# A change to a kernel

A Trainium2 kernel in Tile for eight cores. Each change is traced through the code before it is run; then its result is given, and at the end why.

## The inputs

From the reference program:

~~~python
D_MODEL = 1024
BATCH = 1
SEQ = 512
DEPTH = 1
N_Q_HEADS = 16
N_KV_HEADS = 4
HEAD_DIM = 64
WINDOW = 128
ATTN_BLOCK = WINDOW
SSD_EXPAND = 2
D_INNER = SSD_EXPAND * D_MODEL
SSD_HEAD_DIM = 64
N_SSD_HEADS = D_INNER // SSD_HEAD_DIM
N_SSD_GROUPS = 4
D_STATE = 128
SSD_CONV = 4
CHUNK = 128
D_FF = 2816
FFN_CONV = 3
EPS = 1e-5
NEG = -1e30
Q_DIM = N_Q_HEADS * HEAD_DIM
KV_DIM = N_KV_HEADS * HEAD_DIM
BC_DIM = N_SSD_GROUPS * D_STATE
XBC_DIM = D_INNER + 2 * BC_DIM
IN_SPLITS = (Q_DIM, KV_DIM, KV_DIM, D_INNER, XBC_DIM, N_SSD_HEADS, D_MODEL, D_MODEL)
IN_DIM = sum(IN_SPLITS)
kernel_name = "hybrid_swa_sink_ssd_convffn"
_drawn_inputs = setup_float32
def setup_float32(seed: int = 0) -> dict:
    key = jax.random.key(0)
    ks = jax.random.split(key, 24)
    f32 = jnp.float32
    nrm = lambda k, shape, scale: jax.random.normal(k, shape, f32) * scale
    dt0 = jnp.exp(jax.random.uniform(ks[9], (DEPTH, N_SSD_HEADS), f32,
                                     jnp.log(0.001), jnp.log(0.1)))
    return {
        "x": nrm(ks[0], (BATCH, SEQ, D_MODEL), 1.0),
        "norm1_w": 1.0 + nrm(ks[1], (DEPTH, D_MODEL), 0.02),
        "w_in": nrm(ks[2], (DEPTH, D_MODEL, IN_DIM), D_MODEL ** -0.5),
        "b_gate": nrm(ks[3], (DEPTH, 2 * D_MODEL), 0.02),
        "attn_sinks": nrm(ks[4], (DEPTH, N_Q_HEADS), 0.5),
        "w_attn_o": nrm(ks[5], (DEPTH, Q_DIM, D_MODEL), Q_DIM ** -0.5),
        "ssd_conv_w": nrm(ks[6], (DEPTH, SSD_CONV, XBC_DIM), SSD_CONV ** -0.5),
        "ssd_conv_b": nrm(ks[7], (DEPTH, XBC_DIM), 0.02),
        "dt_bias": dt0 + jnp.log(-jnp.expm1(-dt0)),
        "a_log": jnp.log(jax.random.uniform(ks[10], (DEPTH, N_SSD_HEADS), f32, 1.0, 16.0)),
        "d_skip": 1.0 + nrm(ks[11], (DEPTH, N_SSD_HEADS), 0.02),
        "ssd_norm_w": 1.0 + nrm(ks[12], (DEPTH, D_INNER), 0.02),
        "w_ssd_o": nrm(ks[13], (DEPTH, D_INNER, D_MODEL), D_INNER ** -0.5),
        "w_out": nrm(ks[14], (DEPTH, D_MODEL, D_MODEL), D_MODEL ** -0.5),
        "norm2_w": 1.0 + nrm(ks[15], (DEPTH, D_MODEL), 0.02),
        "w_up": nrm(ks[16], (DEPTH, D_MODEL, 2 * D_FF), D_MODEL ** -0.5),
        "ffn_conv_w": nrm(ks[17], (DEPTH, FFN_CONV, 2 * D_FF), FFN_CONV ** -0.5),
        "ffn_conv_b": nrm(ks[18], (DEPTH, 2 * D_FF), 0.02),
        "w_down": nrm(ks[19], (DEPTH, D_FF, D_MODEL), D_FF ** -0.5),
        "final_norm_w": 1.0 + nrm(ks[20], (D_MODEL,), 0.02),
    }
def setup_float32(seed=0):
    import zlib
    import numpy as np
    out = dict(_drawn_inputs(seed))
    spreads = {}
    factors = {'norm1_w': 3.161,
     'b_gate': 8.0,
     'attn_sinks': 28.496,
     'ssd_conv_b': 3.838,
     'd_skip': 62.704,
     'ssd_norm_w': 5.556,
     'norm2_w': 4.27,
     'ffn_conv_b': 4.311,
     'final_norm_w': 8.709}
    for name, (base, spread) in spreads.items():
        noise = np.random.default_rng([zlib.crc32(name.encode()), seed]).standard_normal(out[name].shape)
        drawn = base * np.exp(spread * noise) if base else spread * noise
        out[name] = __import__('jax').numpy.asarray(drawn.astype(out[name].dtype))
    for name, factor in factors.items():
        out[name] = (out[name] * factor).astype(out[name].dtype)
    return out
def setup_inputs():
    return {k: jnp.asarray(v).astype(jnp.bfloat16) for k, v in setup_float32(0).items()}
~~~

## The kernel

This version passes the check below.

~~~python
import numpy as np
import ml_dtypes
import concourse.bass as bass
from concourse import mybir
F32 = mybir.dt.float32
BF = mybir.dt.bfloat16
I32 = mybir.dt.int32
AF = mybir.ActivationFunctionType
ALU = mybir.AluOpType
AX = mybir.AxisListType
S = 512
D = 1024
EPS = 1e-5
NEG = -1e30
QOFF, KOFF, VOFF, ZOFF, XOFF = 0, 1024, 1280, 1536, 3584
BOFF, COFF, DTOFF, GAOFF, GSOFF = 5632, 6144, 6656, 6688, 7712
DFF = 2816
FT = ((0, 128), (128, 128), (256, 96))
NP = 2
PW = S // NP
CPP = PW // 128
def input_shard_spec():
    return {}
CA, CB, CS = 768, 788, 794
TABW = 802
def _table():
    i = np.arange(128)
    t = np.zeros((8, 128, TABW), np.float64)
    t[:, :, 0:128] = np.eye(128)
    t[:, :, 128:256] = i[:, None] <= i[None, :]
    t[:, :, 256:384] = i[:, None] > i[None, :]
    t[:, :, 384:512] = 1.0
    t[:, :, 512:640] = np.where(i[None, :] > i[:, None], 0.0, NEG)
    t[:, :, 640:768] = np.where(i[None, :] <= i[:, None], 0.0, NEG)
    for c in range(8):
        tiles = [2 * c, 2 * c + 1, 16 + 4 * (c % 2) + c // 2]
        for u, tl in enumerate(tiles):
            for tap in range(4):
                t[c, tap * 24 + tl, CA + 4 * u + tap] = 1.0
            t[c, 96 + tl, CA + 16 + u] = 1.0
        t[c, c, CB] = 0.5
        t[c, 8 + c, CB + 1] = 0.5
        t[c, 16 + 2 * c, CB + 2] = 1.0
        t[c, 17 + 2 * c, CB + 3] = 1.0
        t[c, 32 + c, CB + 4] = 0.5
        for r in range(8):
            t[c, :, CS + r] = 1.0 if r // 2 == c // 2 else 0.0
    return t.astype(ml_dtypes.bfloat16)
def kernel(tc, ins, outs):
    nc = tc.nc
    pid = nc.partition_id()
    kv = pid // 2
    G = [list(range(8))]
    id_d = nc.inline_tensor(np.eye(128).astype(ml_dtypes.bfloat16), name="own_id")
    tab_d = nc.inline_tensor(_table(), name="own_tab")
    from contextlib import ExitStack
    with ExitStack() as es:
        sb = es.enter_context(tc.sbuf_pool(name="sb", bufs=1))
        wk = es.enter_context(tc.sbuf_pool(name="wk", bufs=2))
        ps = es.enter_context(tc.psum_pool(name="ps", bufs=3))
        es.enter_context(tc.manual_schedule())
        _n = [0]
        def T(shape, dt=BF, name=None):
            _n[0] += 1
            return sb.tile(shape, dt, name=name or f"t{_n[0]}")
        def W(shape, dt, tag, bufs=2):
            _n[0] += 1
            return wk.tile(shape, dt, name=f"w{_n[0]}", tag=tag, bufs=bufs)
        def P(tag="A"):
            _n[0] += 1
            return ps.tile([128, 512], F32, name=f"p{_n[0]}", tag=tag, bufs={"A": 3, "B": 3, "C": 2}[tag])
        w_in = ins["w_in"][0].rearrange("(k p) c -> p k c", p=128)
        x_sb = T([128, 4, 1024], name="x_sb")
        x_r = ins["x"][0].rearrange("(a p) c -> p a c", p=128)
        cst = T([128, TABW], name="cst")
        ident, low, up, ones = (cst[:, 128 * i:128 * (i + 1)] for i in range(4))
        msk = cst[:, 512:768]
        sel = cst[:, CS:CS + 8]
        wq = T([128, 8, 128], name="wq")
        wkk = T([128, 8, 2, 64], name="wkk")
        wvdt = T([128, 8, 68], name="wvdt")
        wxs = T([128, 8, 256], name="wxs")
        wbc = T([128, 8, 128], name="wbc")
        wz = T([128, 8, 256], name="wz")
        wg = T([128, 8, 2, 128], name="wg")
        xo_sb = T([128, 4, 128], name="xo_sb")
        wao = T([128, 8, 128], name="wao")
        wso = T([128, 16, 128], name="wso")
        wout = T([128, 8, 128], name="wout")
        wu = T([128, 8, 2, 352], name="wu")
        wu_r = ins["w_up"][0].rearrange("(k p) c -> p k c", p=128)
        wd = [T([m, 8, 128], name=f"wd{i}") for i, (o, m) in enumerate(FT)]
        wd_r = ins["w_down"][0].rearrange("(r q) c -> q r c", q=352)
        my = bass.ds(pid * 128, 128)
        def ld(dst, src):
            nc.sync.dma_start(out=dst, in_=src)
        def ldv(dst, src):
            nc.gpsimd.dma_start(out=dst, in_=src)
        vecN = T([8, 128], name="vecN")
        vecA = T([120, 128], name="vecA")
        vecB = T([40, 128], name="vecB")
        vecF = T([8, 352], name="vecF")
        row = T([128, 16], name="row")
        fwb = T([128, 128], name="fwb")
        ld(x_sb[:, 0, :], x_r[:, 0, :])
        ld(x_sb[:, 1, :], x_r[:, 1, :])
        ld(cst[:, 0:128], id_d[:, :])
        ld(x_sb[:, 2, :], x_r[:, 2, :])
        ld(x_sb[:, 3, :], x_r[:, 3, :])
        ld(wvdt[:, :, 0:64], w_in[:, :, bass.ds(kv * 64 + VOFF, 64)])
        ld(wvdt[:, :, 64:68], w_in[:, :, bass.ds(pid * 4 + DTOFF, 4)])
        ld(cst[:, 128:TABW], tab_d[bass.ds(pid, 1), :, 128:TABW].rearrange("o p r -> (o p) r"))
        ld(wq[:], w_in[:, :, my])
        ldv(vecN[:], ins["norm1_w"][0].rearrange("(k p) -> k p", p=128))
        ldv(vecA[0:96, :], ins["ssd_conv_w"][0].rearrange("t (k p) -> (t k) p", p=128))
        ldv(vecA[96:120, :], ins["ssd_conv_b"][0].rearrange("(k p) -> k p", p=128))
        ld(row[:, 0:4], ins["dt_bias"][:, bass.ds(pid * 4, 4)].broadcast_to([128, 4]))
        ld(row[:, 4:8], ins["a_log"][:, bass.ds(pid * 4, 4)].broadcast_to([128, 4]))
        ld(row[:, 8:12], ins["d_skip"][:, bass.ds(pid * 4, 4)].broadcast_to([128, 4]))
        ld(row[:, 12:14], ins["attn_sinks"][:, bass.ds(pid * 2, 2)].broadcast_to([128, 2]))
        ld(wkk[:, :, 0, :], w_in[:, :, bass.ds(kv * 64 + KOFF, 64)])
        ld(wbc[:], w_in[:, :, bass.ds((pid % 2) * (COFF - BOFF) + kv * 128 + BOFF, 128)])
        ld(wxs[:], w_in[:, :, bass.ds(pid * 256 + XOFF, 256)])
        ld(wz[:], w_in[:, :, bass.ds(pid * 256 + ZOFF, 256)])
        ld(wg[:, :, 0, :], w_in[:, :, bass.ds(pid * 128 + GAOFF, 128)])
        ld(wg[:, :, 1, :], w_in[:, :, bass.ds(pid * 128 + GSOFF, 128)])
        ld(wao[:], ins["w_attn_o"][0].rearrange("(k p) c -> p k c", p=128)[:, :, my])
        ld(xo_sb[:], x_r[:, :, my])
        ld(wso[:], ins["w_ssd_o"][0].rearrange("(k p) c -> p k c", p=128)[:, :, my])
        ldv(vecF[0:6, :], ins["ffn_conv_w"][0].rearrange("t (v c) -> (t v) c", v=2)[:, bass.ds(pid * 352, 352)])
        ldv(vecF[6:8, :], ins["ffn_conv_b"].rearrange("o (v c) -> (o v) c", v=2)[:, bass.ds(pid * 352, 352)])
        ldv(vecB[0:16, :], ins["b_gate"][0].rearrange("(k p) -> k p", p=128))
        ldv(vecB[16:32, :], ins["ssd_norm_w"][0].rearrange("(k p) -> k p", p=128))
        ldv(vecB[32:40, :], ins["norm2_w"][0].rearrange("(k p) -> k p", p=128))
        ldv(fwb[:], ins["final_norm_w"][my].unsqueeze(0).broadcast_to([128, 128]))
        xnT = T([128, 8, 512], name="xnT")
        v_sb = T([128, 4, 64], name="v_sb")
        qT = T([128, 2, 512], name="qT")
        kT = T([128, 512], name="kT")
        attnT = T([128, 512], name="attnT")
        dec = T([128, 4, 4, 128], name="dec")
        Eb = T([128, 4, 4, 128], name="Eb")
        diag = T([128, 3, 4, 128], name="diag")
        dgD = T([128, 2, 128], name="dgD")
        cbuf = T([128, 3, 515], name="cbuf")
        cout = T([128, 4, 512], name="cout")
        zs = T([128, 2, 512], name="zs")
        tg = T([128, 2, 512], name="tg")
        xoT = T([128, 512], F32, name="xoT")
        xow = T([128, 512], F32, name="xow")
        n1w = T([128, 8], F32, name="n1w")
        v1 = T([128, 20], F32, name="v1")
        v1b = T([128, 5], F32, name="v1b")
        v2 = T([128, 24], F32, name="v2")
        fdg = T([128, 6, 3, 128], name="fdg")
        hT = T([128, 512], F32, name="hT")
        hTb = T([128, 512], BF, name="hTb")
        ubuf = T([128, 6, 514], name="ubuf")
        rb = T([128, 14], F32, name="rb")
        nsk = T([128, 2], F32, name="nsk")
        negA = T([128, 4], F32, name="negA")
        dtr = T([128, 4, 4], F32, name="dtr")
        dta = T([128, 4, 4], F32, name="dta")
        dt = T([128, 4, 4], F32, name="dt")
        dA = T([128, 4, 4], F32, name="dA")
        dAb = T([128, 4, 4], BF, name="dAb")
        dcy = T([128, 2, 4, 4], F32, name="dcy")
        ss1 = T([128, 4], F32, name="ss1")
        ssh = T([128, 4, 2], F32, name="ssh")
        rs1 = T([128, 4], F32, name="rs1")
        dgx = T([128, 4, 128], name="dgx")
        eps_t = T([128, 1], F32, name="eps_t")
        wz0 = T([128, 512], name="wz0")
        mhalf = T([128, 4], F32, name="mhalf")
        FW = 130
        at_all = [T([128, 8, CPP * FW], name=f"at_all{i}") for i in range(NP)]
        ssq_all = [T([128, 8, CPP], F32, name=f"ssq_all{i}") for i in range(NP)]
        y_all = [T([128, 8, 2, PW], name=f"y_all{i}") for i in range(NP)]
        cm_all = [T([128, 8, PW], name=f"cm_all{i}") for i in range(NP)]
        h_all = [T([128, 8, PW], name=f"h_all{i}") for i in range(NP)]
        hsq_all = [T([128, 8, CPP], F32, name=f"hsq_all{i}") for i in range(NP)]
        g_all = [[y_all[i][:, :, 0, :], y_all[i][:, :, 1, :], cm_all[i][0:96, :, :]] for i in range(NP)]
        shared = [t for i in range(NP) for t in (at_all[i], ssq_all[i], y_all[i], cm_all[i], h_all[i], hsq_all[i])]
        nc.vector.memset(wz0[:], 0.0)
        nc.vector.memset(eps_t[:], EPS)
        nc.vector.memset(mhalf[:], -0.5)
        nc.scalar.preload_act_table_set("natural_log_exp_and_others")
        nc.gpsimd.memset(qT[:], 0.0)
        nc.gpsimd.memset(cbuf[:, :, 0:3], 0.0)
        nc.gpsimd.memset(ubuf[:, :, 0:2], 0.0)
        cc = es.enter_context(tc.collective(replica_groups=G, shared_outs=[t[:] for t in shared], sems=12 * NP + 2))
        sidx = [0]
        def ag(dst, src, pat="R p f -> S p R f"):
            s = cc.sems[sidx[0]]
            sidx[0] += 1
            inc = cc.remote_dma_broadcast_einops(dst, src, remote_sem=s, repeat=pat)
            cc.wait_inc(s, inc, acquire=[dst])
        pv1 = P("C")
        pz = P("B")
        for w in range(12):
            nc.tensor.matmul(pz[:], lhsT=wz0[:, 0:128], rhs=wz0[:], start=True, stop=True)
            if w == 7:
                nc.tensor.matmul(pv1[:, 0:8], lhsT=vecN[:], rhs=ident[0:8, 0:8], start=True, stop=True)
        def sumsq(a):
            junk = W([128, 1024], BF, "junk")
            nc.scalar.activation(junk[:, 0:512], x_sb[:, a, 0:512], AF.Square, accum_out=ssh[:, a, 0:1])
            nc.vector.scalar_tensor_tensor(junk[:, 512:1024], x_sb[:, a, 512:1024], 1.0, x_sb[:, a, 512:1024], op0=ALU.mult,
                                           op1=ALU.mult, accum_out=ssh[:, a, 1:2])
            if a % 2:
                nc.vector.tensor_tensor(ss1[:, a - 1:a + 1], ssh[:, a - 1:a + 1, 0], ssh[:, a - 1:a + 1, 1], op=ALU.add)
        def rstd1(e):
            sl = slice(2 * e, 2 * e + 2)
            nc.scalar.activation(rs1[:, sl], ss1[:, sl], AF.Ln, bias=eps_t[:, 0:1], scale=1.0 / D)
            nc.scalar.activation(rs1[:, sl], rs1[:, sl], AF.Exp, scale=-0.5)
        def dgx1(e):
            for a in (2 * e, 2 * e + 1):
                nc.vector.tensor_scalar(dgx[:, a, :], ident, rs1[:, a:a + 1], None, op0=ALU.mult)
        def transposes(e, mid=None):
            banks = []
            for kk in range(4):
                p = P("AB"[kk % 2])
                for q in range(2):
                    k = 2 * kk + q
                    for a in range(2):
                        nc.tensor.matmul(p[:, 256 * q + 128 * a:256 * q + 128 * a + 128],
                                         lhsT=x_sb[:, 2 * e + a, 128 * k:128 * k + 128], rhs=dgx[:, 2 * e + a, :],
                                         start=True, stop=True)
                banks.append(p)
            for n, (kk, q) in enumerate(((0, 0), (2, 0), (0, 1), (2, 1), (1, 0), (3, 0), (1, 1), (3, 1))):
                if n == 2 and mid:
                    mid()
                k = 2 * kk + q
                ps_, xs_ = banks[kk][:, 256 * q:256 * q + 256], xnT[:, k, 256 * e:256 * e + 256]
                if kk < 2:
                    nc.scalar.activation(xs_, ps_, AF.Copy, scale=n1w[:, k:k + 1])
                else:
                    nc.vector.tensor_scalar(xs_, ps_, n1w[:, k:k + 1], None, op0=ALU.mult)
        def proj(w_ap, i, tag="A"):
            p = P(tag)
            for k in range(8):
                nc.tensor.matmul(p[:, 0:PW], lhsT=w_ap(k), rhs=xnT[:, k, PW * i:PW * i + PW], start=(k == 0), stop=(k == 7))
            return p
        pvd = P("C")
        def vdt(e):
            for a in (2 * e, 2 * e + 1):
                for k in range(8):
                    nc.tensor.matmul(pvd[:, 128 * a:128 * a + 68], lhsT=xnT[:, k, 128 * a:128 * a + 128], rhs=wvdt[:, k, :],
                                     start=(k == 0), stop=(k == 7))
        def vdt2():
            pvd4 = pvd[:].rearrange("p (a c) -> p a c", a=4)
            nc.vector.tensor_tensor(dtr[:], pvd4[:, :, 64:68], rb[:, 0:4].unsqueeze(1).broadcast_to([128, 4, 4]), op=ALU.add)
            nc.vector.tensor_copy(v_sb[:], pvd4[:, :, 0:64])
            nc.scalar.activation(dta[:], dtr[:], AF.Abs)
            nc.scalar.activation(dta[:], dta[:], AF.Exp, scale=-1.0)
            nc.scalar.activation(dta[:], dta[:], AF.Ln, bias=1.0)
        def dts():
            nc.vector.scalar_tensor_tensor(dt[:], dtr[:], 0.0, dta[:], op0=ALU.max, op1=ALU.add)
            nc.vector.tensor_tensor(dA[:], dt[:], negA[:].unsqueeze(1).broadcast_to([128, 4, 4]), op=ALU.mult)
            nc.vector.tensor_copy(dAb[:], dA[:])
        def dcys():
            pds = P("C")
            dAf = dAb[:].rearrange("p c h -> p (c h)")
            nc.tensor.matmul(pds[:, 0:16], lhsT=up, rhs=dAf, start=True, stop=True)
            nc.tensor.matmul(pds[:, 16:32], lhsT=ones, rhs=dAf, start=True, stop=True)
            nc.scalar.activation(dcy[:].rearrange("p a c h -> p (a c h)"), pds[:, 0:32], AF.Exp)
        tris = {}
        def mktri(c, eng):
            tris[c] = W([128, 4, 128], BF, "tri", bufs=4)
            for h in range(4):
                eng.tensor_scalar(tris[c][:, h, :], low, dA[:, c, h:h + 1], None, op0=ALU.mult)
        def decays(c):
            p = P("BCAA"[c])
            nc.tensor.matmul(p[:], lhsT=up, rhs=tris[c][:].rearrange("p h l -> p (h l)"), start=True, stop=True)
            nc.scalar.activation(dec[:, c, :, :].rearrange("p h l -> p (h l)"), p[:], AF.Exp)
            if c > 0:
                pe = P("C")
                nc.tensor.matmul(pe[:], lhsT=ones, rhs=tris[c][:].rearrange("p h l -> p (h l)"), start=True, stop=True)
                nc.scalar.activation(Eb[:, c, :, :].rearrange("p j l -> p (j l)"), pe[:], AF.Exp)
        def qproj(i):
            cs = slice(PW * i, PW * i + PW)
            p = proj(lambda k: wq[:, k, :], i)
            for h in range(2):
                hs = slice(64 * h, 64 * h + 64)
                nc.scalar.activation(qT[hs, h, cs], p[hs, 0:PW], AF.Copy, scale=0.125)
        def kproj(i):
            cs = slice(PW * i, PW * i + PW)
            p = proj(lambda k: wkk[:, k, :, :].rearrange("p a b -> p (a b)"), i)
            nc.scalar.activation(kT[:, cs], p[:, 0:PW], AF.Copy)
        at = {}
        def scoresM(i):
            mx = W([128, CPP, 2], F32, "mx")
            scs = []
            for bl in range(CPP):
                b = i * CPP + bl
                kw = 128 if b == 0 else 256
                sc = P("B")
                scv = sc[:, 0:2 * kw].rearrange("p (h k) -> p h k", h=2)
                for h in range(2):
                    nc.tensor.matmul(scv[:, h, :], lhsT=ident, rhs=msk[:, 256 - kw:256], start=True, stop=False)
                    nc.tensor.matmul(scv[:, h, :], lhsT=qT[:, h, 128 * b:128 * b + 128],
                                     rhs=kT[:, 128 * b + 128 - kw:128 * b + 128], start=False, stop=True)
                scs.append(scv)
            at[i] = (scs, mx)
        def scoresR(i, bl):
            scs, mx = at[i][0:2]
            nc.vector.tensor_reduce(mx[:, bl, :], scs[bl], axis=AX.X, op=ALU.max)
            if bl < CPP - 1:
                return
            ngm = W([128, CPP, 2], F32, "ngm")
            sink = rb[:, 12:14].unsqueeze(1).broadcast_to([128, CPP, 2])
            nsink = nsk[:].unsqueeze(1).broadcast_to([128, CPP, 2])
            nc.vector.scalar_tensor_tensor(ngm[:], mx[:], -1.0, nsink, op0=ALU.mult, op1=ALU.min)
            sk = W([128, CPP, 2], F32, "sk")
            nc.vector.tensor_tensor(sk[:], ngm[:], sink, op=ALU.add)
            at[i] = (scs, ngm, sk)
        def exps(i):
            B = CPP
            scs, ngm, sk = at[i]
            nc.scalar.activation(sk[:], sk[:], AF.Exp)
            pr = W([128, B, 2, 256], BF, "pr")
            den = W([128, B, 2], F32, "den")
            for bl in range(B):
                kw = 128 if i * B + bl == 0 else 256
                for h in range(2):
                    nc.scalar.activation(pr[:, bl, h, 0:kw], scs[bl][:, h, :], AF.Exp, bias=ngm[:, bl, h:h + 1],
                                         accum_out=den[:, bl, h:h + 1])
            at[i] = (sk, pr, den)
        def probs(i):
            sk, pr, den = at[i]
            nc.vector.tensor_tensor(den[:], den[:], sk[:], op=ALU.add)
            rden = W([128, CPP, 2], BF, "rden")
            with nc.allow_low_precision("the normalised probabilities are bf16"):
                nc.vector.reciprocal(rden[:], den[:])
            at[i] = (rden, pr)
        def pv(i):
            pr = at[i][1]
            prTs = []
            for bl in range(CPP):
                b = i * CPP + bl
                nk = 1 if b == 0 else 2
                pt = P("B")
                ptv = pt[:, 0:256 * nk].rearrange("p (h t q) -> p h t q", h=2, t=nk)
                for h in range(2):
                    for t in range(nk):
                        nc.tensor.matmul(ptv[:, h, t, :], lhsT=pr[:, bl, h, 128 * t:128 * t + 128], rhs=ident,
                                         start=True, stop=True)
                prT = W([128, 2, 2, 128], BF, "prT")
                if bl == 0 or i == 0:
                    nc.vector.tensor_copy(prT[:, :, 0:nk, :], ptv)
                else:
                    nc.scalar.activation(prT[:, :, 0:nk, :], ptv, AF.Copy)
                prTs.append(prT)
            return prTs
        def pv2(i, prTs):
            rden = at[i][0]
            po = P("C")
            for bl in range(CPP):
                b = i * CPP + bl
                nk = 1 if b == 0 else 2
                for h in range(2):
                    for t in range(nk):
                        nc.tensor.matmul(po[64 * h:64 * h + 64, 128 * bl:128 * bl + 128], lhsT=v_sb[:, b + 1 - nk + t, :],
                                         rhs=prTs[bl][:, h, t, :], start=(t == 0), stop=(t == nk - 1))
            for bl in range(CPP):
                for h in range(2):
                    nc.tensor.matmul(po[64 * h:64 * h + 64, PW + 128 * bl:PW + 128 * bl + 128],
                                     lhsT=rden[:, bl, h:h + 1].broadcast_to([128, 64]), rhs=ident, start=True, stop=True)
            rd = W([128, PW], F32, "rd")
            nc.scalar.activation(rd[:], po[:, PW:2 * PW], AF.Copy)
            nc.vector.tensor_tensor(attnT[:, PW * i:PW * i + PW], po[:, 0:PW], rd[:], op=ALU.mult)
            ag(at_all[i][:, :, 0:PW], attnT[:, PW * i:PW * i + PW])
        def tabN():
            nc.vector.tensor_copy(n1w[:], pv1[:, 0:8])
        def tab1():
            nc.tensor.matmul(pv1[:, 8:28], lhsT=vecA[:], rhs=cst[0:120, CA:CA + 20], start=True, stop=True)
            nc.vector.tensor_copy(v1[:], pv1[:, 8:28])
        def tab1b():
            nc.vector.tensor_copy(rb[:], row[:, 0:14])
            nc.vector.tensor_scalar(nsk[:], row[:, 12:14], -1.0, None, op0=ALU.mult)
            expA = W([128, 4], F32, "expA")
            nc.scalar.activation(expA[:], rb[:, 4:8], AF.Exp)
            nc.vector.tensor_scalar(negA[:], expA[:], -1.0, None, op0=ALU.mult)
            nc.vector.tensor_copy(wkk[:, :, 1, :], wkk[:, :, 0, :])
        def mkdiag(t, eng):
            for u in range(4):
                eng.tensor_scalar(diag[:, t, u, :], ident, v1[:, 4 * t + u:4 * t + u + 1], None, op0=ALU.mult)
        def mkD():
            for j in range(2):
                for e in range(2):
                    nc.vector.tensor_scalar(dgD[64 * e:64 * e + 64, j, :], ident[64 * e:64 * e + 64, :],
                                            rb[64 * e:64 * e + 64, 8 + 2 * j + e:9 + 2 * j + e], None, op0=ALU.mult)
        pv2s = []
        def tab2():
            p = P("C")
            for f, (o, m) in enumerate(FT):
                nc.tensor.matmul(p[0:m, 8 * f:8 * f + 8], lhsT=vecF[:, o:o + m], rhs=ident[0:8, 0:8], start=True, stop=True)
            nc.tensor.matmul(p[:, 24:29], lhsT=vecB[:], rhs=cst[0:40, CB:CB + 5], start=True, stop=True)
            pv2s.append(p)
        def tab2b():
            p = pv2s[0]
            for f, (o, m) in enumerate(FT):
                nc.vector.tensor_copy(v2[0:m, 8 * f:8 * f + 8], p[0:m, 8 * f:8 * f + 8])
            nc.vector.tensor_copy(v1b[:], p[:, 24:29])
        def mkfdg():
            for f, (o, m) in enumerate(FT):
                for v in range(2 if f else 0):
                    for u in range(3):
                        cc_ = 8 * f + 2 * u + v
                        nc.gpsimd.tensor_scalar(fdg[0:m, 3 * v + f, u, 0:m], ident[0:m, 0:m], v2[0:m, cc_:cc_ + 1], None, op0=ALU.mult)
        def tabx():
            p = P("C")
            for a in range(4):
                nc.tensor.matmul(p[:, 128 * a:128 * a + 128], lhsT=xo_sb[:, a, :], rhs=ident, start=True, stop=True)
            nc.vector.tensor_copy(xoT[:], p[:])
            nc.vector.tensor_scalar(xow[:], xoT[:], v1b[:, 4:5], 2.0, op0=ALU.mult, op1=ALU.mult)
        wts = [lambda k: wxs[:, k, 0:128], lambda k: wxs[:, k, 128:256], lambda k: wbc[:, k, :]]
        def cproj(t, i, act=False):
            p = proj(wts[t], i)
            if act:
                nc.scalar.activation(cbuf[:, t, 3 + PW * i:3 + PW * i + PW], p[:, 0:PW], AF.Copy)
            else:
                nc.vector.tensor_copy(cbuf[:, t, 3 + PW * i:3 + PW * i + PW], p[:, 0:PW])
        def conv(t, i):
            pc = P()
            for u in range(4):
                nc.tensor.matmul(pc[:, 0:PW], lhsT=diag[:, t, u, :], rhs=cbuf[:, t, PW * i + u:PW * i + u + PW],
                                 start=(u == 0), stop=(u == 3))
            if t == 2:
                bc = W([128, PW], BF, "bc")
                nc.scalar.activation(bc[:], pc[:, 0:PW], AF.Silu, bias=v1[:, 18:19])
                ag(y_all[i][:, :, 0, :], bc[:])
            else:
                nc.scalar.activation(cout[:, t, PW * i:PW * i + PW], pc[:, 0:PW], AF.Silu, bias=v1[:, 16 + t:17 + t])
        def bcin(i):
            nc.vector.tensor_copy(cout[:, 2:4, PW * i:PW * i + PW], y_all[i][:, bass.ds(kv * 2, 2), 0, :])
        def zproj(j, i):
            p = proj(lambda k: wz[:, k, 128 * j:128 * j + 128], i)
            nc.scalar.activation(zs[:, j, PW * i:PW * i + PW], p[:, 0:PW], AF.Silu)
        def gate(j, i, tag="A"):
            p = proj(lambda k: wg[:, k, j, :], i, tag)
            nc.scalar.activation(tg[:, j, PW * i:PW * i + PW], p[:, 0:PW], AF.Tanh, scale=0.5, bias=v1b[:, j:j + 1])
        def rsqrt(v, n, dt_=BF):
            y = W([128, n], dt_, f"ny{dt_}")
            nc.gpsimd.tensor_tensor(y[:], v[:], mhalf[:, 0:n], op=ALU.pow)
            return y
        def rbm(rs, n):
            p = P("C")
            for c in range(n):
                nc.tensor.matmul(p[:, 128 * c:128 * c + 128], lhsT=rs[:, c:c + 1].broadcast_to([128, 128]), rhs=ident,
                                 start=True, stop=True)
            return p
        st8 = {}
        prevb, prevf = {}, {}
        def ssdA1(i):
            c0 = i * CPP
            nb = min(CPP, 3 - c0)
            p = P("B")
            for cl in range(CPP):
                cs = slice(128 * (c0 + cl), 128 * (c0 + cl) + 128)
                nc.tensor.matmul(p[:, 128 * cl:128 * cl + 128], lhsT=cout[:, 2, cs], rhs=cout[:, 3, cs], start=True, stop=True)
                if cl < nb:
                    nc.tensor.matmul(p[:, 256 + 128 * cl:384 + 128 * cl], lhsT=cout[:, 2, cs], rhs=ident, start=True, stop=True)
            cbm = W([128, CPP, 128], BF, "cbm")
            nc.vector.tensor_tensor(cbm[:], p[:, 0:256].rearrange("p (c l) -> p c l", c=CPP),
                                    low.unsqueeze(1).broadcast_to([128, CPP, 128]), op=ALU.mult)
            Bs = W([128, CPP, 128], BF, "Bs")
            nc.scalar.activation(Bs[:, 0:nb, :], p[:, 256:256 + 128 * nb].rearrange("p (c l) -> p c l", c=nb), AF.Copy)
            M = W([128, CPP, 4, 128], BF, "M", bufs=1)
            for cl in range(CPP):
                nc.vector.tensor_tensor(M[:, cl, :, :], dec[:, c0 + cl, :, :],
                                        cbm[:, cl, :].unsqueeze(1).broadcast_to([128, 4, 128]), op=ALU.mult)
            st8[i] = [Bs, M]
        def ssdA2(i):
            c0 = i * CPP
            nb = min(CPP, 3 - c0)
            p = P("B")
            for cl in range(CPP):
                for j in range(2):
                    nc.tensor.matmul(p[:, 256 * cl + 128 * j:256 * cl + 128 * j + 128],
                                     lhsT=cout[:, j, 128 * (c0 + cl):128 * (c0 + cl) + 128], rhs=ident, start=True, stop=True)
            xc = W([128, CPP, 4, 64], BF, "xc")
            nc.vector.tensor_tensor(xc[:], p[:].rearrange("p (c h e) -> p c h e", c=CPP, h=4),
                                    dt[:, c0:c0 + CPP, :].unsqueeze(3).broadcast_to([128, CPP, 4, 64]), op=ALU.mult)
            xcd = W([128, CPP, 4, 64], BF, "xcd")
            nc.vector.tensor_tensor(xcd[:, 0:nb], xc[:, 0:nb], dcy[:, 0, c0:c0 + nb, :].unsqueeze(3).broadcast_to([128, nb, 4, 64]),
                                    op=ALU.mult)
            st8[i] += [xc, xcd]
        def ssdB(i):
            py = P("A")
            pyv = py[:].rearrange("p (j l) -> p j l", j=2)
            for j in range(2):
                nc.tensor.matmul(pyv[:, j, :], lhsT=dgD[:, j, :], rhs=cout[:, j, PW * i:PW * i + PW], start=(j == 0), stop=False)
            for cl in range(CPP):
                c = i * CPP + cl
                ls = slice(128 * cl, 128 * cl + 128)
                Bs, M, xc, xcd = (t[:, cl] for t in st8[i])
                if c < 3:
                    pst = P("B")
                    nc.tensor.matmul(pst[:, 0:256], lhsT=Bs, rhs=xcd.rearrange("p h e -> p (h e)"), start=True, stop=True)
                    pn = W([128, 256], F32, "pn")
                    pb = W([128, 256], BF, "pb")
                    if c == 0:
                        nc.vector.tensor_copy(pb[:], pst[:, 0:256])
                        nc.scalar.activation(pn[:], pst[:, 0:256], AF.Copy)
                    else:
                        nc.vector.tensor_tensor(pn[:].rearrange("p (h e) -> p h e", h=4),
                                                prevf[c - 1][:].rearrange("p (h e) -> p h e", h=4),
                                                dcy[:, 1, c, :].unsqueeze(2).broadcast_to([128, 4, 64]), op=ALU.mult)
                        nc.vector.tensor_tensor(pb[:], pn[:], pst[:, 0:256], op=ALU.add)
                        if c < 2:
                            nc.vector.tensor_tensor(pn[:], pn[:], pst[:, 0:256], op=ALU.add)
                    prevf[c], prevb[c] = pn, pb
                for h in range(4):
                    j, e = divmod(h, 2)
                    nc.tensor.matmul(pyv[64 * e:64 * e + 64, j, ls], lhsT=xc[:, h, :], rhs=M[:, h, :],
                                     start=False, stop=False)
            return pyv
        def ssdB2(i, pyv):
            for cl in range(CPP):
                c = i * CPP + cl
                if c == 0:
                    continue
                ls = slice(128 * cl, 128 * cl + 128)
                CE = ces[c]
                for h in range(4):
                    j, e = divmod(h, 2)
                    nc.tensor.matmul(pyv[64 * e:64 * e + 64, j, ls], lhsT=prevb[c - 1][:, 64 * h:64 * h + 64], rhs=CE[:, h, :],
                                     start=False, stop=(cl == CPP - 1 and h >= 2))
        ces = {}
        def mkCE(i):
            for c in range(i * CPP, i * CPP + CPP):
                if c > 0:
                    ces[c] = W([128, 4, 128], BF, "CE")
                    nc.vector.tensor_tensor(ces[c][:], Eb[:, c, :, :],
                                            cout[:, 3, 128 * c:128 * c + 128].unsqueeze(1).broadcast_to([128, 4, 128]), op=ALU.mult)
        def ssdC(i, pyv):
            y = W([128, 2, PW], BF, "y")
            nc.vector.tensor_tensor(y[:], pyv, zs[:, :, PW * i:PW * i + PW], op=ALU.mult)
            sq = W([128, 2, PW], BF, "sq")
            nc.scalar.activation(sq[:], y[:], AF.Square)
            return y, sq
        def ssdD(i, y, sq):
            pss = P("C")
            for cl in range(CPP):
                for j in range(2):
                    nc.tensor.matmul(pss[:, cl:cl + 1], lhsT=sq[:, j, 128 * cl:128 * cl + 128], rhs=ones[:, 0:1],
                                     start=(j == 0), stop=(j == 1))
            ssq = W([128, CPP], F32, "ssq")
            nc.vector.tensor_scalar(ssq[:], pss[:, 0:CPP], 1.0 / 512, EPS / 2, op0=ALU.mult, op1=ALU.add)
            ag(ssq_all[i][:], ssq[:])
        def ssq_in(i):
            v = W([128, CPP], F32, "v0")
            nc.vector.tensor_reduce(v[:], ssq_all[i][:, bass.ds(kv * 2, 2), :].rearrange("p r c -> p c r"), axis=AX.X, op=ALU.add)
            return rsqrt(v, CPP)
        def hsq_in(i):
            v = W([128, CPP], F32, "vh")
            nc.vector.tensor_reduce(v[:], hsq_all[i][:].rearrange("p r c -> p c r"), axis=AX.X, op=ALU.add)
            return rsqrt(v, CPP)
        def ynorm(i, y, pR):
            yn = W([128, 2, PW], BF, "yn")
            for j in range(2):
                nc.vector.scalar_tensor_tensor(yn[:, j, :], y[:, j, :], v1b[:, 2 + j:3 + j], pR[:, 0:PW], op0=ALU.mult, op1=ALU.mult)
                ag(y_all[i][:, :, j, :], yn[:, j, :])
        c1s, c2s, pas = {}, {}, {}
        def mixA(i):
            pa = P("C")
            for k in range(8):
                nc.tensor.matmul(pa[:, 0:PW], lhsT=wao[:, k, :], rhs=at_all[i][:, k, 0:PW], start=(k == 0), stop=(k == 7))
            pas[i] = pa
        def mixA2(i):
            cs = slice(PW * i, PW * i + PW)
            pa = pas[i]
            c1s[i] = W([128, PW], F32, "c1")
            nc.vector.scalar_tensor_tensor(c1s[i][:], tg[:, 0, cs], 1.0, pa[:, 0:PW], op0=ALU.add, op1=ALU.mult)
        def mixB(i, mid=None, at_k=4):
            pss = P("C")
            for k in range(16):
                if k == at_k and mid:
                    mid()
                j, r = divmod(k, 8)
                nc.tensor.matmul(pss[:, 0:PW], lhsT=wso[:, 2 * r + j, :], rhs=y_all[i][:, r, j, :], start=(k == 0), stop=(k == 15))
            return pss
        def mixB2(i, pss):
            cs = slice(PW * i, PW * i + PW)
            c2s[i] = W([128, PW], F32, "c2")
            nc.vector.scalar_tensor_tensor(c2s[i][:], tg[:, 1, cs], 1.0, pss[:, 0:PW], op0=ALU.add, op1=ALU.mult)
        def mixS(i):
            cm = W([128, PW], BF, "cm")
            nc.vector.tensor_tensor(cm[:], c1s[i][:], c2s[i][:], op=ALU.add)
            ag(cm_all[i][:], cm[:])
        def mixC(i):
            cs = slice(PW * i, PW * i + PW)
            pm = P("C")
            for k in range(8):
                nc.tensor.matmul(pm[:, 0:PW], lhsT=wout[:, k, :], rhs=cm_all[i][:, k, :], start=(k == 0), stop=(k == 7))
            hw = W([128, PW], BF, "hw")
            nc.vector.scalar_tensor_tensor(hw[:], pm[:, 0:PW], v1b[:, 4:5], xow[:, cs], op0=ALU.mult, op1=ALU.add)
            ag(h_all[i][:], hw[:])
            nc.vector.scalar_tensor_tensor(hT[:, cs], pm[:, 0:PW], 0.5, xoT[:, cs], op0=ALU.mult, op1=ALU.add)
            sq = W([128, PW], BF, "hsq")
            nc.scalar.activation(sq[:], hT[:, cs], AF.Square)
            hsqs[i] = sq
            nc.vector.tensor_copy(hTb[:, cs], hT[:, cs])
        hsqs = {}
        def mixD(i):
            sq = hsqs[i]
            ph = P("C")
            for cl in range(CPP):
                nc.tensor.matmul(ph[:, cl:cl + 1], lhsT=sq[:, 128 * cl:128 * cl + 128], rhs=ones[:, 0:1], start=True, stop=True)
            hs = W([128, CPP], F32, "hs")
            nc.vector.tensor_scalar(hs[:], ph[:, 0:CPP], 1.0 / D, EPS / 8, op0=ALU.mult, op1=ALU.add)
            ag(hsq_all[i][:], hs[:])
        Rs = {}
        def ffnR(i, pR):
            Rs[i] = W([128, PW], F32, "R")
            nc.scalar.activation(Rs[i][:], pR, AF.Copy)
        def upm(f, v, i, tag="A"):
            o, m = FT[f]
            p = P(tag)
            for k in range(8):
                nc.tensor.matmul(p[0:m, 0:PW], lhsT=wu[:, k, v, o:o + m], rhs=h_all[i][:, k, :], start=(k == 0), stop=(k == 7))
            return p
        def upe(f, v, i, p):
            o, m = FT[f]
            nc.vector.tensor_tensor(ubuf[0:m, 3 * v + f, 2 + PW * i:2 + PW * i + PW], p[0:m, 0:PW], Rs[i][0:m, :], op=ALU.mult)
        def up_(f, v, i, tag="A"):
            upe(f, v, i, upm(f, v, i, tag))
        def fcm(f, v, i, tag="B"):
            o, m = FT[f]
            pc = P(tag)
            for u in range(3):
                nc.tensor.matmul(pc[0:m, 0:PW], lhsT=fdg[0:m, 3 * v + f, u, 0:m],
                                 rhs=ubuf[0:m, 3 * v + f, PW * i + u:PW * i + u + PW], start=(u == 0), stop=(u == 2))
            return pc
        def fsg(f, i):
            o, m = FT[f]
            pg = fcm(f, 1, i)
            sg = W([128, PW], BF, "sg")
            nc.scalar.activation(sg[0:m, :], pg[0:m, 0:PW], AF.Silu, bias=v2[0:m, 8 * f + 7:8 * f + 8])
            return sg
        def fconv(f, i, send=True, sg=None):
            return fconvB(f, i, *fconvA(f, i, sg), send=send)
        def fconvA(f, i, sg=None):
            sg = sg or fsg(f, i)
            return sg, fcm(f, 0, i, "C")
        def fconvB(f, i, sg, pc, send=True):
            o, m = FT[f]
            gg = W([128, PW], BF, "gg", bufs=6)
            nc.vector.scalar_tensor_tensor(gg[0:m, :], pc[0:m, 0:PW], v2[0:m, 8 * f + 6:8 * f + 7], sg[0:m, :],
                                           op0=ALU.add, op1=ALU.mult)
            if send:
                ag(g_all[i][f], gg[0:m, :])
            return gg[0:m, :]
        def taps(f, v, i):
            o, m = FT[f]
            col = lambda u: v2[0:m, 8 * f + 2 * u + v:8 * f + 2 * u + v + 1]
            src = lambda u: ubuf[0:m, 3 * v + f, PW * i + u:PW * i + u + PW]
            t = W([128, PW], F32, "taps", bufs=4)
            nc.scalar.activation(t[0:m, :], src(0), AF.Identity, bias=col(3), scale=col(0))
            for u in (1, 2):
                nc.vector.scalar_tensor_tensor(t[0:m, :], src(u), col(u), t[0:m, :], op0=ALU.mult, op1=ALU.add)
            return t
        def fconvV(f, i, ts=None, eng=None):
            o, m = FT[f]
            t1, t0 = ts or (taps(f, 1, i), taps(f, 0, i))
            sg = W([128, PW], BF, "sg")
            nc.scalar.activation(sg[0:m, :], t1[0:m, :], AF.Silu)
            gg = W([128, PW], BF, "gg", bufs=6)
            (eng or vec).tensor_tensor(gg[0:m, :], t0[0:m, :], sg[0:m, :], op=ALU.mult)
            ag(g_all[i][f], gg[0:m, :])
        def down1(c, fs_, p=None, tag="B"):
            i, cl = divmod(c, CPP)
            if p is None:
                p = P(tag)
                nc.tensor.matmul(p[:, 0:128], lhsT=hTb[:, 128 * c:128 * c + 128], rhs=ident, start=True, stop=False)
            for f in fs_:
                for r in range(8):
                    nc.tensor.matmul(p[:, 0:128], lhsT=g_all[i][f][:, r, 128 * cl:128 * cl + 128], rhs=wd[f][:, r, :],
                                     start=False, stop=(f == 2 and r == 7))
            return p
        def down2(c, p):
            i, cl = divmod(c, CPP)
            fin = W([128, FW // 2], F32, "fin", bufs=4)
            jk = W([128, 128], BF, "jk")
            nc.vector.tensor_tensor(fin[:, 0:64].bitcast(BF), p[:, 0:128], fwb[:], op=ALU.mult)
            nc.scalar.activation(jk[:], p[:, 0:128], AF.Square, accum_out=fin[:, 64:65])
            ag(f_all(c).bitcast(F32), fin[:])
        def f_all(c):
            i, cl = divmod(c, CPP)
            flat = at_all[i][:].rearrange("p r f -> p (r f)")
            return flat[:, 8 * FW * cl:8 * FW * (cl + 1)].rearrange("p (r f) -> p r f", r=8)
        def outr(*cs):
            n = len(cs)
            st = W([128, n], F32, f"st{n}", bufs=2)
            for e, c in enumerate(cs):
                nc.vector.tensor_reduce(st[:, e:e + 1], f_all(c)[:, :, 128:130].bitcast(F32), axis=AX.XY, op=ALU.add)
            rs = W([128, n], F32, f"rso{n}")
            nc.scalar.activation(rs[:], st[:], AF.Ln, bias=eps_t[:, 0:1], scale=1.0 / D)
            nc.scalar.activation(rs[:], rs[:], AF.Exp, scale=-0.5)
            return [rs[:, e:e + 1] for e in range(n)]
        def outw(c, rs, *engs):
            fa = f_all(c)
            n = 8 // len(engs)
            for e, eng in enumerate(engs):
                ot = xnT[:, 2 * c:2 * c + 2, :].rearrange("p a (r f) -> p (a r) f", f=128)[:, n * e:n * e + n, :]
                nc.vector.tensor_scalar(ot, fa[:, n * e:n * e + n, 0:128], rs, None, op0=ALU.mult)
                eng.dma_start(out=outs[0][0][128 * c:128 * c + 128, 128 * n * e:128 * n * (e + 1)],
                              in_=ot.rearrange("p r f -> p (r f)"))
        pool, vec = nc.gpsimd, nc.vector
        sumsq(0)
        sumsq(1)
        tabN()
        rstd1(0)
        sumsq(2)
        dgx1(0)
        sumsq(3)
        def mid1():
            rstd1(1)
            dgx1(1)
        transposes(0, mid1)
        tab1()
        mkdiag(2, pool)
        mkdiag(0, pool)
        transposes(1)
        vdt(0)
        tab1b()
        tab2()
        qproj(0)
        vdt(1)
        vdt2()
        tab2b()
        kproj(0)
        dts()
        mktri(2, pool)
        mkdiag(1, pool)
        mktri(0, vec)
        mktri(1, vec)
        cproj(2, 0)
        dcys()
        decays(0)
        scoresM(0)
        for bl in range(CPP):
            scoresR(0, bl)
        decays(1)
        mktri(3, vec)
        exps(0)
        decays(2)
        cproj(0, 0)
        decays(3)
        conv(2, 0)
        probs(0)
        cproj(1, 0)
        pool.memset(wout[:, 0, 0:1], 0.0)
        ld(wout[:], ins["w_out"][0].rearrange("(k p) c -> p k c", p=128)[:, :, my])
        ld(wu[:, :, 0, :], wu_r[:, :, bass.ds(pid * 352, 352)])
        ld(wu[:, :, 1, :], wu_r[:, :, bass.ds(pid * 352 + DFF, 352)])
        mkfdg()
        a0 = pv(0)
        zproj(0, 0)
        pv2(0, a0)
        conv(0, 0)
        mkD()
        zproj(1, 0)
        conv(1, 0)
        bcin(0)
        cproj(2, 1, act=True)
        ssdA1(0)
        mkCE(0)
        conv(2, 1)
        ssdA2(0)
        cproj(0, 1, act=True)
        py0 = ssdB(0)
        cproj(1, 1, act=True)
        ssdB2(0, py0)
        y0 = ssdC(0, py0)
        conv(0, 1)
        zproj(0, 1)
        ssdD(0, *y0)
        bcin(1)
        rs0 = ssq_in(0)
        conv(1, 1)
        tabx()
        zproj(1, 1)
        gate(0, 0)
        ynorm(0, y0[0], rbm(rs0, CPP))
        gate(1, 0)
        for t in wd:
            pool.memset(t[:, 0, 0:1], 0.0)
        for i, (o, m) in enumerate(FT):
            ld(wd[i][:], wd_r[o:o + m, :, my])
        ssdA1(1)
        ssdA2(1)
        mkCE(1)
        qproj(1)
        mixA(0)
        mixA2(0)
        py1 = ssdB(1)
        kproj(1)
        ssdB2(1, py1)
        y1 = ssdC(1, py1)
        scoresM(1)
        scoresR(1, 0)
        def mid0():
            ssdD(1, *y1)
            scoresR(1, 1)
        pm0 = mixB(0, mid0)
        exps(1)
        rs1_ = ssq_in(1)
        mixB2(0, pm0)
        mixS(0)
        gate(0, 1)
        ynorm(1, y1[0], rbm(rs1_, CPP))
        a1 = pv(1)
        probs(1)
        gate(1, 1)
        pv2(1, a1)
        nc.scalar.preload_act_table_set("silu_and_others")
        mixC(0)
        pm1 = mixB(1)
        mixD(0)
        mixA(1)
        rh0 = hsq_in(0)
        mixB2(1, pm1)
        mixA2(1)
        mixS(1)
        u0 = upm(0, 0, 0)
        ffnR(0, rbm(rh0, CPP)[:, 0:PW])
        u1 = upm(0, 1, 0)
        upe(0, 0, 0, u0)
        upe(0, 1, 0, u1)
        u2 = upm(1, 0, 0)
        u3 = upm(1, 1, 0, "B")
        ts = taps(0, 1, 0), taps(0, 0, 0)
        mixC(1)
        u4 = upm(2, 0, 0)
        upe(1, 0, 0, u2)
        u5 = upm(2, 1, 0)
        upe(1, 1, 0, u3)
        mixD(1)
        fconvV(0, 0, ts, pool)
        upe(2, 0, 0, u4)
        fc = fconvA(1, 0)
        upe(2, 1, 0, u5)
        u1 = upm(0, 1, 1)
        rh1 = hsq_in(1)
        t1 = taps(2, 1, 0)
        fconvB(1, 0, *fc)
        t0 = taps(2, 0, 0)
        pR = rbm(rh1, CPP)
        u0 = upm(0, 0, 1)
        ffnR(1, pR[:, 0:PW])
        u2 = upm(1, 1, 1)
        upe(0, 1, 1, u1)
        upe(0, 0, 1, u0)
        fconvV(2, 0, (t1, t0), pool)
        d0 = down1(0, (0,))
        d1 = down1(1, (0,))
        u3 = upm(1, 0, 1)
        upe(1, 1, 1, u2)
        u4 = upm(2, 1, 1)
        fconvV(0, 1, None, pool)
        upe(1, 0, 1, u3)
        d0 = down1(0, (1,), d0)
        d1 = down1(1, (1,), d1)
        upe(2, 1, 1, u4)
        t1 = taps(1, 1, 1)
        t0 = taps(1, 0, 1)
        sg = fsg(2, 1)
        u5 = upm(2, 0, 1)
        d0 = down1(0, (2,), d0)
        upe(2, 0, 1, u5)
        fconvV(1, 1, (t1, t0))
        fconv(2, 1, sg=sg)
        nc.scalar.preload_act_table_set("natural_log_exp_and_others")
        d2 = down1(2, (0,))
        d3 = down1(3, (0,), tag="C")
        down2(0, d0)
        d1 = down1(1, (2,), d1)
        down2(1, d1)
        d2 = down1(2, (1,), d2)
        d3 = down1(3, (1,), d3)
        down2(2, down1(2, (2,), d2))
        down2(3, down1(3, (2,), d3))
        ra, rb_ = outr(0, 1)
        outw(0, ra, nc.sync)
        outw(1, rb_, nc.sync)
        rc, rd_ = outr(2), outr(3)
        outw(2, rc[0], nc.sync)
        outw(3, rd_[0], nc.sync, nc.scalar)
~~~

## The check

Each version is built for the chip and then run in the instruction-level simulator with its race detector on. The run must end, and the outputs must be finite and agree with the reference within bounds. A version can fail by a data race, a semaphore race, a deadlock, NaN or inf, wrong values, a read of memory that it has not written, or a refusal by the build. The simulator fills memory that was never written with NaN and refuses most reads of bytes that still belong to an earlier tile. Tile gives a tile its slot at its first write; tiles of one tag take their slots in the order in which the code first writes them, while other ready work may be reordered; a deadlock over slots is found when the kernel is built.

## Change 1, to the kernel above

~~~diff
--- before.py
+++ after.py
@@ -651,14 +651,14 @@
             if send:
                 ag(g_all[i][f], gg[0:m, :])
             return gg[0:m, :]
-        def taps(f, v, i):
+        def taps(f, v, i, eng=None):
             o, m = FT[f]
             col = lambda u: v2[0:m, 8 * f + 2 * u + v:8 * f + 2 * u + v + 1]
             src = lambda u: ubuf[0:m, 3 * v + f, PW * i + u:PW * i + u + PW]
             t = W([128, PW], F32, "taps", bufs=4)
             nc.scalar.activation(t[0:m, :], src(0), AF.Identity, bias=col(3), scale=col(0))
             for u in (1, 2):
-                nc.vector.scalar_tensor_tensor(t[0:m, :], src(u), col(u), t[0:m, :], op0=ALU.mult, op1=ALU.add)
+                (eng or vec).scalar_tensor_tensor(t[0:m, :], src(u), col(u), t[0:m, :], op0=ALU.mult, op1=ALU.add)
             return t
         def fconvV(f, i, ts=None, eng=None):
             o, m = FT[f]
@@ -845,7 +845,7 @@
         rh1 = hsq_in(1)
         t1 = taps(2, 1, 0)
         fconvB(1, 0, *fc)
-        t0 = taps(2, 0, 0)
+        t0 = taps(2, 0, 0, pool)
         pR = rbm(rh1, CPP)
         u0 = upm(0, 0, 1)
         ffnR(1, pR[:, 0:PW])
@@ -853,36 +853,38 @@
         upe(0, 1, 1, u1)
         upe(0, 0, 1, u0)
         fconvV(2, 0, (t1, t0), pool)
+        u3 = upm(1, 0, 1)
+        ta = taps(0, 1, 1)
+        tb = taps(0, 0, 1, pool)
+        upe(1, 1, 1, u2)
         d0 = down1(0, (0,))
-        d1 = down1(1, (0,))
-        u3 = upm(1, 0, 1)
-        upe(1, 1, 1, u2)
         u4 = upm(2, 1, 1)
-        fconvV(0, 1, None, pool)
         upe(1, 0, 1, u3)
+        fconvV(0, 1, (ta, tb))
         d0 = down1(0, (1,), d0)
-        d1 = down1(1, (1,), d1)
+        t1 = taps(1, 1, 1)
         upe(2, 1, 1, u4)
-        t1 = taps(1, 1, 1)
         t0 = taps(1, 0, 1)
-        sg = fsg(2, 1)
         u5 = upm(2, 0, 1)
         d0 = down1(0, (2,), d0)
+        t2 = taps(2, 1, 1, pool)
         upe(2, 0, 1, u5)
         fconvV(1, 1, (t1, t0))
-        fconv(2, 1, sg=sg)
+        down2(0, d0)
+        d1 = down1(1, (0, 1, 2))
+        t3 = taps(2, 0, 1)
+        fconvV(2, 1, (t2, t3))
         nc.scalar.preload_act_table_set("natural_log_exp_and_others")
+        down2(1, d1)
         d2 = down1(2, (0,))
         d3 = down1(3, (0,), tag="C")
-        down2(0, d0)
-        d1 = down1(1, (2,), d1)
-        down2(1, d1)
+        ra, = outr(0)
+        outw(0, ra, nc.sync)
         d2 = down1(2, (1,), d2)
         d3 = down1(3, (1,), d3)
         down2(2, down1(2, (2,), d2))
         down2(3, down1(3, (2,), d3))
-        ra, rb_ = outr(0, 1)
-        outw(0, ra, nc.sync)
+        rb_, = outr(1)
         outw(1, rb_, nc.sync)
         rc, rd_ = outr(2), outr(3)
         outw(2, rc[0], nc.sync)
~~~

### Trace

1. Hunks in diff order.
 - `taps` gains `eng=None`; its two `scalar_tensor_tensor` go to `(eng or vec)`. Tag "taps" (4 slots), `ubuf`, `v2`.
 - `t0 = taps(2, 0, 0, pool)`: tail of `t0` on GpSimd, f=2, m=96.
 - Second-half block: `u3` moves above `d0`; `ta`, `tb` (pool) are built early; the first `d1` is removed; `fconvV(0, 1, (ta, tb))` multiplies on vec; `t1` moves up; `sg = fsg(2, 1)` and `fconv(2, 1, sg=sg)` go, replaced by `t2`, `t3`, `fconvV(2, 1, (t2, t3))`. PSUM tags A, B, C; tags sg, gg.
 - `down2(0, d0)` moves before the table preload; `d1` is one call `down1(1, (0, 1, 2))`.
 - `outr(0, 1)` splits into `outr(0)` and `outr(1)`; `outw(0)` comes before `down2(2)`. Tags st1, rso1; `at_all[0]`, `xnT`.

2. Is the GpSimd instruction legal in its operands? `src(u)` is `ubuf`, SBUF bf16; `col(u)` is a `v2` column, SBUF F32 `[m,1]`; `t` is SBUF F32. No operand is PSUM, so the rule that GpSimd cannot touch PSUM, which the Trainium skill's PSUM page states, is kept. All operands start at partition 0. The kernel already sends `eng.tensor_scalar` with a pointer scalar and `tensor_tensor` to that engine. Whether the fused three-operand form is accepted there the Trainium skill does not say. No printed line refuses it, so a residual risk stays open.

3. Does the in-place pair on GpSimd read stale bytes? The u=1 instruction writes `t[0:m]`, and u=2 reads and rewrites the same partitions at the same offsets. The GPSIMD page warns about a Pool instruction reading partitions that a different core wrote in the preceding instruction. Here core k reads only its own 16 partitions, and Tile orders accesses to a tile in any case. The ACT `Identity` write of `t` before u=1 is a cross-engine dependency that Tile tracks. Closed.

4. Who writes `ubuf` before each moved taps? For i=1 the source columns are 256+u to 511+u of a 514-wide row; column 256 and 257 come from the block-0 `upe`, which writes 2..257, and the rest from the block-1 `upe`, 258..513.
 - `ta`, `tb` follow `upe(0, 1, 1, u1)` and `upe(0, 0, 1, u0)`.
 - `t1 = taps(1, 1, 1)` follows `upe(1, 1, 1, u2)`; `t0` follows `upe(1, 0, 1, u3)`.
 - `t2` follows `upe(2, 1, 1, u4)`; `t3` follows `upe(2, 0, 1, u5)`.
 Every source is written first. The names are also right: `fconvV` unpacks `t1, t0 = ts`, gate (v=1) first, and `(ta, tb)` and `(t2, t3)` are both v=1 then v=0.

5. Does tap-based f=2 compute what the removed matmul path did? The bias column `col(3)` is `8f+6+v`: 22 for v=0 and 23 for v=1. The old path used `8 * f + 7` inside Silu and `8 * f + 6` as the added scalar. The same numbers result, with F32 accumulation in place of bf16 diagonals. `mkfdg` remains needed only for f=1 in `fconvA(1, 0)`. Rows 0..95 of `v2` for f=2 are filled by `tab2b`. Values agree.

6. "taps" slots, in first-write order: #1,#2 (0,·,0); #3,#4 (2,·,0); #5 `ta`, #6 `tb`; #7,#8 (1,·,1); #9 `t2`, #10 `t3`. #5 and #6 take slots of #1 and #2, last read in `fconvV(0, 0, ts, pool)`, earlier. #7 and #8 take #3 and #4, last read in `fconvV(2, 0, (t1, t0), pool)`, earlier. #9 and #10 take #5 and #6, last read in `fconvV(0, 1, (ta, tb))`, earlier. No slot waits on a later instruction.

7. PSUM A (3 slots). From `u1 = upm(0, 1, 1)` on: u1, u0, u2, u3, u4, u5. u3 reuses u1's bank, and `upe(0, 1, 1, u1)` precedes it. u4 reuses u0's bank, with `upe(0, 0, 1, u0)` earlier. u5 reuses u2's bank, with `upe(1, 1, 1, u2)` earlier. No cycle.

8. PSUM B (3) and C (2). B: u3 of block 0, `fsg(1, 0)`, d0, d1, d2. d1 takes block-0 u3's bank, read by `upe(1, 1, 0, u3)`; d2 takes the `fsg(1, 0)` bank, read by its Silu. C: `fconvA` pc, pR, d3; d3 takes pc's bank, read in `fconvB(1, 0, *fc)`. All earlier in the text. Open groups d0, d2, d3 each own a bank, so no other `start=True` clears their written-bits; `stop` falls at f=2, r=7 for the single-call d1 too.

9. Collective semaphores: pv2 2, conv 2, ssdD 2, ynorm 4, mixS 2, mixC 2, mixD 2, the g sends 6, down2 4, in all 26 = 12*2+2. The removed `fconv(2, 1)` sent once, and `fconvV(2, 1)` sends once. Each call takes its own entry, and the order is the same on all cores. gg: six tiles over six slots. sg: two slots, each read by the multiply directly after its Silu.

10. Can a remote write hit bytes a peer still reads? The g(2,1) send lands in `cm_all[1]` of every core; it needs R from `hsq_all[1]` of all cores, which each sends after its `mixC(1)` product. The g(0,1) and g(1,1) sends land in `y_all[1]`, whose readers in `mixB(1)` precede each peer's cm and h. `down2(0)` writes `at_all[0]`, and needs g of block 0 from everyone, sent long after `mixA(0)`. Ordered.

11. Does the early `outr(0)` collide with f data of chunk 1 in the same tile? `f_all(0)` is flat columns 0..1039 and `f_all(1)` 1040..2079, disjoint. Could a core block for ever? DVE waits for `down2(0)` of all peers; each peer sends it before its own `outr(0)`, so nothing waits on a later step. The same holds for `outw(0)`'s SP DMA standing before later sends.

12. `outw(0)` overwrites `xnT[:, 0:2, :]`. The last `xnT` read is in `gate(1, 1)`, well before. rso1 has 2 slots and four tiles: `outr(2)` reuses that of chunk 0, whose `outw(0)` is done, and `outr(3)` that of chunk 1, whose `outw(1)` stands above. `ra, = outr(0)` unpacks a one-element list. Sound.

13. Activation tables: `down2(0)`'s Square now runs while `silu_and_others` is preloaded, as the Square in `mixC(1)` does. The last Silu, in `fconvV(2, 1, (t2, t3))`, precedes the preload of `natural_log_exp_and_others`, and the first Ln, in `outr(0)`, follows it. Nothing evaluates under a set that is left behind.

14. Weighing: the data flow, slots, banks, semaphores and cross-core order all close. The riskiest new access is the GpSimd `(eng or vec).scalar_tensor_tensor(t[0:m, :], src(u), col(u), t[0:m, :]...)`; its SBUF operands and same-partition reads close what the code can show, with a build refusal of that opcode on GpSimd as the remaining doubt. The version is expected to pass.

Verdict before the run: it passes the check (chance of passing: 77 in 100).

### Result

The version was refused by the build.

~~~text
ValueError: I-1196: Engine Pool is invalid for TensorScalarPtr instruction. Must be DVE. A scalar_tensor_tensor runs only on the Vector engine (DVE), and the compiler refuses the program. Use nc.vector.scalar_tensor_tensor
~~~

## Trying a fix

The message rejects `scalar_tensor_tensor` on Pool: the fused form runs only on the Vector engine. The changed line in `taps`, `(eng or vec).scalar_tensor_tensor(...)`, sends it to `pool` in the calls `taps(2, 0, 0, pool)`, `taps(0, 0, 1, pool)` and `taps(2, 1, 1, pool)`. Step 2 left exactly this acceptance open. The repair has to supply the same multiply and add on Pool in forms that the kernel already issues there: `tensor_scalar` with a `v2` column, as in `mkfdg`, and `tensor_tensor`, as in `rsqrt`. The product needs scratch; tag "rd" has the same shape and dtype, and `pv2(1, a1)` is its last user. Mending `taps` cures all three calls and keeps the offload, which routing them back to `vec` would undo.

~~~diff
--- before.py
+++ after.py
@@ -659,5 +659,10 @@
             nc.scalar.activation(t[0:m, :], src(0), AF.Identity, bias=col(3), scale=col(0))
             for u in (1, 2):
-                (eng or vec).scalar_tensor_tensor(t[0:m, :], src(u), col(u), t[0:m, :], op0=ALU.mult, op1=ALU.add)
+                if eng:
+                    prod = W([128, PW], F32, "rd")
+                    eng.tensor_scalar(prod[0:m, :], src(u), col(u), None, op0=ALU.mult)
+                    eng.tensor_tensor(t[0:m, :], t[0:m, :], prod[0:m, :], op=ALU.add)
+                else:
+                    vec.scalar_tensor_tensor(t[0:m, :], src(u), col(u), t[0:m, :], op0=ALU.mult, op1=ALU.add)
             return t
         def fconvV(f, i, ts=None, eng=None):
~~~

No fused instruction reaches Pool any more, and both replacements use SBUF operands from partition 0. Six products rotate through the two existing "rd" slots; each is read by the add directly after it, so no slot waits on later work and SBUF does not grow. The separate F32 product adds one small rounding. The remaining risk is a fault in the reordered tail that the refusal hid, since the first version never reached the simulator; banks, slots and sends recount cleanly. Chance of passing: 88 in 100.

The patched version passed the check.

The run confirms that the split form builds and passes the check; the patched version was not run on a chip. The patch cures the fault and adds no order beyond the data flow and the reuse of the two "rd" slots. It gives up the fused instruction: each of the six steps on Pool becomes two, with the F32 product stored between them. The forecast's added rounding is not shown: neither the printed code nor the run tells whether the fused form rounds its product as well. No other printed line sends this form to Pool.

## Why change 1 failed

Whether an engine has an opcode is a question apart from where its operands lie: memory, dtype and partitions play no part in this refusal. The rule that decides the case comes from the build's message. Before the change the line in `taps` was bound to `nc.vector`, the one engine that has the fused form, and that binding protected it.

On a chip. The build refuses this version, so no program exists and nothing reaches a chip.

The trace in hindsight. Step 2 asked the right question and then let "No printed line refuses it" stand as a residual risk; step 14 turned that into an expected pass. The assumption was that `tensor_scalar` and `tensor_tensor` on Pool speak for the fused form.

The printed code held a hint, not a proof: every `scalar_tensor_tensor` in the passing kernel is on `nc.vector`, while the compute instructions given to Pool are `tensor_scalar`, `tensor_tensor` and `memset`, even where `eng` is a parameter. The rule itself had to be known.

Recounting the sends in step 9: 2 for `pv2`, 2 `conv`, 2 `ssdD`, 4 `ynorm`, 2 each for `mixS`, `mixC` and `mixD`, 6 g sends and 4 `down2` make 26, as stated. The slot orders of steps 6 to 8 agree with the pass of the patched version, which keeps those hunks; the failing version never ran.

Step 9 is inexact on one point: the `sg` of `fconvA(1, 0)` is read in the later `fconvB(1, 0, *fc)`, not directly after its Silu. That read still stands before `fconvV(0, 1, (ta, tb))`, which takes the slot next, so the conclusion holds.

To carry over. When a change moves an existing vector instruction to GpSimd, check that this very opcode exists on that engine; a `scalar_tensor_tensor` does not, while `tensor_tensor` and `tensor_scalar` in this kernel do.
